# A change to a kernel

A Trainium2 kernel in raw Bass. Each change is traced through the code before it is run; then its result is given, and at the end why.

## The inputs

From the reference program:

~~~python
D_MODEL = 2048
BATCH = 1
SEQ = 256
DEPTH = 2
HEAD_DIM = 64
BLOCK = 128
GROUP_WIDTH = D_MODEL // 4
MIX_WIDTH = 4 * GROUP_WIDTH
ROPE_THETA = 10000.0
NEG_INF = -1e30
LN_EPS = 1e-5
RMS_EPS = 1e-5
A_HEADS = GROUP_WIDTH // HEAD_DIM
A_KV_HEADS = 2
SWA_WINDOW = 128
B_HEADS = GROUP_WIDTH // (2 * HEAD_DIM)
B_VDIM = 2 * HEAD_DIM
C_HEADS = GROUP_WIDTH // HEAD_DIM
DILATION_PAIRS = ((128, 1), (512, 4), (2048, 16))
D_HEADS = GROUP_WIDTH // HEAD_DIM
IDX_HEADS = 8
IDX_DIM = 64
DSA_TOPK_MAX = 256
PEER_HEADS = 8
PEER_TOPK = 16
N_KEYS = 128
N_EXPERTS = N_KEYS * N_KEYS
PEER_QDIM = 256
PEER_HALF = PEER_QDIM // 2
PEER_BLOCK = 128
ALPHA = (2 * DEPTH) ** 0.25
BETA = (8 * DEPTH) ** -0.25
VALUE_SLOTS = (2, 5, 8, 11)
IN_WIDTH = sum(IN_SPLITS)
kernel_name = 'hybrid_headgroup_swa_diff_dilated_dsa_peer_deepnorm'
_drawn_inputs = setup_inputs
def setup_inputs(seed: int = 0) -> dict:
    key = jax.random.key(seed)
    ks = jax.random.split(key, 14)
    f = jnp.float32
    offsets = np.concatenate([[0], np.cumsum(IN_SPLITS)])
    col_scale = np.ones((IN_WIDTH,), np.float32)
    for slot in VALUE_SLOTS:
        col_scale[offsets[slot]:offsets[slot + 1]] = BETA
    x = jax.random.normal(ks[0], (BATCH, SEQ, D_MODEL), f)
    w_in = jax.random.normal(ks[1], (DEPTH, D_MODEL, IN_WIDTH), f) * (D_MODEL ** -0.5) * jnp.asarray(col_scale)
    attn_sinks = 0.5 * jax.random.normal(ks[2], (DEPTH, A_HEADS), f)
    diff_lambda = 0.1 * jax.random.normal(ks[3], (DEPTH, 4, HEAD_DIM), f)
    diff_norm_g = 1.0 + 0.02 * jax.random.normal(ks[4], (DEPTH, B_VDIM), f)
    w_out = jax.random.normal(ks[5], (DEPTH, MIX_WIDTH, D_MODEL), f) * (MIX_WIDTH ** -0.5) * BETA
    ln1_g = 1.0 + 0.02 * jax.random.normal(ks[6], (DEPTH, D_MODEL), f)
    ln1_b = 0.02 * jax.random.normal(ks[7], (DEPTH, D_MODEL), f)
    peer_wq = jax.random.normal(ks[8], (DEPTH, D_MODEL, PEER_HEADS * PEER_QDIM), f) * (D_MODEL ** -0.5)
    peer_keys = jax.random.normal(ks[9], (DEPTH, PEER_HEADS, 2, N_KEYS, PEER_HALF), f) * (PEER_HALF ** -0.5)
    peer_u = jax.random.normal(ks[10], (DEPTH, N_EXPERTS, D_MODEL), f) * (D_MODEL ** -0.5)
    peer_v = jax.random.normal(ks[11], (DEPTH, N_EXPERTS, D_MODEL), f) * BETA * (PEER_HEADS ** -0.5)
    ln2_g = 1.0 + 0.02 * jax.random.normal(ks[12], (DEPTH, D_MODEL), f)
    ln2_b = 0.02 * jax.random.normal(ks[13], (DEPTH, D_MODEL), f)
    return {'x': x, 'w_in': w_in, 'attn_sinks': attn_sinks, 'diff_lambda': diff_lambda,
            'diff_norm_g': diff_norm_g, 'w_out': w_out, 'ln1_g': ln1_g, 'ln1_b': ln1_b,
            'peer_wq': peer_wq, 'peer_keys': peer_keys, 'peer_u': peer_u, 'peer_v': peer_v,
            'ln2_g': ln2_g, 'ln2_b': ln2_b}
def setup_inputs(seed=0):
    import zlib
    import numpy as np
    out = dict(_drawn_inputs(seed))
    spreads = {}
    factors = {'attn_sinks': 8.0, 'diff_lambda': 5.29, 'diff_norm_g': 7.636}
    for name, (base, spread) in spreads.items():
        noise = np.random.default_rng([zlib.crc32(name.encode()), seed]).standard_normal(out[name].shape)
        drawn = base * np.exp(spread * noise) if base else spread * noise
        out[name] = __import__('jax').numpy.asarray(drawn.astype(out[name].dtype))
    for name, factor in factors.items():
        out[name] = (out[name] * factor).astype(out[name].dtype)
    return out
~~~

## The kernel

This version passes the check below. Parts that the changes do not touch are left out, as marked.

~~~python
from contextlib import ExitStack
import math
import numpy as np
import concourse.bass as bass
from concourse import mybir
F32 = mybir.dt.float32
F32R = mybir.dt.float32r
U32 = mybir.dt.uint32
ALU = mybir.AluOpType
ACT = mybir.ActivationFunctionType
AX = mybir.AxisListType.X
P = 128
DEPTH, D, L = 2, 2048, 256
NB = L // P
DC = D // P
W = 512
HD = 64
# ... lines 18 to 20 left out
NRAW, NSPLIT = 4, 4
BODY = 2 * NRAW
# ... lines 23 to 26 left out
SCALE = HD ** -0.5
# ... lines 28 to 30 left out
NE = NKEY * NKEY
G_AQ, G_BQ, G_BK, G_CQ, G_CK, G_DQ, G_IQ, G_MIX, G_BV, G_CV = range(10)
NG_IN = 10
KC = HT // W
HPG = DC // KC
NT = NE // P
N_IN, N_OUT, N_WQ, N_U, N_V = NG_IN * HPG, D // W * HPG, D // W * HPG, 2 * NT, 2 * NT
AT_IN = 0
AT_OUT = AT_IN + N_IN
AT_WQ = AT_OUT + N_OUT
AT_U = AT_WQ + N_WQ
AT_V = AT_U + N_U
N_HALVES = AT_V + N_V
# ... lines 44 to 62 left out
def score_operands(kind, h, part):
# ... lines 64 to 66 left out
        return PAIR["bq"] + h, PAIR["bk"] + h, part
    if kind == "C":
# ... lines 69 to 75 stand in the diff
    g_dram = nc.dram_tensor("gelu_scratch", [NKEY, P, L], F32, kind="Internal").ap()
    with ExitStack() as ctx:
        def sb(name, shape, dt=F32):
            return ctx.enter_context(nc.sbuf_tensor(name, shape, dt))
        x = sb("x", [P, NB, D])
        xh = sb("xh", [P, DC, L], F32R)
        xl = sb("xl", [P, DC, L], F32R)
# ... lines 83 to 86 left out
        scr = sb("scr", [P, 4096])
        ident = sb("ident", [P, P])
        iota_k = sb("iota_k", [P, NKEY])
        par = sb("par", [P, 8 + 128 + 4])
        st = sb("st", [P, 4, N_ITEMS])
        small = sb("small", [P, 80])
# ... lines 93 to 98 stand in the diff
        key_now = sb("key_now", [P, 2, NKEY])
        cand = sb("cand", [P, PK * PK])
# ... lines 101 to 109 left out
        lay_b = par[:, 136:140]
# ... lines 111 to 118 left out
        qk_t, at = region(0, 32, L)
        vals, at = region(at, NB, V_END)
        mixed, at = region(at, NB, D)
        bias_causal, at = region(at, L)
        bias_swa, at = region(at, L)
        bias_dil, at = region(at, L)
        count_dil, at = region(at, L)
        trig, at = region(at, NB, 2, HD)
        lamp_b, at = region(at, 4 * HD)
        assert at <= 16384
        ln_gb, at = region(0, 2, D)
        q_t, at = region(at, 2 * PH, L)
        keys_sb, at = region(at, 2 * PH, NKEY)
        assert at <= 16384
        gates = arena[:, :].rearrange("p (i t) -> p i t", t=P)
# ... lines 134 to 139 stand in the diff
        relu = [scr[:, 2048 + i * L:2048 + (i + 1) * L] for i in range(2)]
        iscore = [scr[:, 2560 + b * L:2560 + (b + 1) * L] for b in range(NB)]
# ... lines 142 to 157 left out
        bank = [ctx.enter_context(nc.psum_tensor(f"bank{i}", [P, W], F32)) for i in range(8)]
        first_sem = ctx.enter_context(nc.semaphore("setup_loaded"))
        first_in = [ctx.enter_context(nc.semaphore(f"first_in{i}")) for i in range(NRAW)]
        sems = []
        def sem(name):
            s = ctx.enter_context(nc.semaphore(name))
            sems.append(s)
            return s
        raw_in = [sem(f"raw_in{i}") for i in range(NRAW)]
        hi_done, lo_done, half_used = sem("hi_done"), sem("lo_done"), sem("half_used")
        par_in, mask_in = sem("par_in"), sem("mask_in")
        turned, turn_hi, turn_lo = sem("turned"), sem("turn_hi"), sem("turn_lo")
# ... lines 170 to 173 left out
        exp_done, sink_exp = sem("exp_done"), sem("sink_exp")
        mixed_probs, p_turned, p_stored = sem("mixed_probs"), sem("p_turned"), sem("p_stored")
        pv_done, head_out = sem("pv_done"), sem("head_out")
        rms_sum, rms_root, rms_scaled, mixed_done = sem("rms_sum"), sem("rms_root"), sem("rms_scaled"), sem("mixed_done")
# ... lines 178 to 185 stand in the diff
        gate_arg, gate_exp, routed = sem("gate_arg"), sem("gate_exp"), sem("routed")
        route_step = sem("route_step")
        sel_turned, sel_stored = sem("sel_turned"), sem("sel_stored")
# ... lines 189 to 194 left out
        prod_done, ah_done, al_done = sem("prod_done"), sem("ah_done"), sem("al_done")
        y_done = sem("y_done")
        dve_step = sem("dve_step")
        with nc.Block() as block:
            @block.sync
            def _(sp):
                sp.dma_start(x[:], x_in).then_inc(first_sem, 16)
                sp.dma_start(ident[:], eye).then_inc(first_sem, 16)
                sp.dma_start(iota_k[:], iota.partition_broadcast(P)).then_inc(first_sem, 16)
# ... lines 204 to 209 stand in the diff
                if len(t.shape) == 2:
                    return s
                names = [f"d{i}" for i in range(len(t.shape) - 1)]
                return s.rearrange(f"a {' '.join(names)} -> (a {names[0]}) {' '.join(names[1:])}")
            with nc.Block() as block:
                @block.sync
                def _(sp):
# ... lines 217 to 219 left out
                    def tiles(t):
                        def src(m):
# ... lines 222 to 227 left out
                    sp.dma_start(sinks_b, sinks[bass.ds(layer, 1)].partition_broadcast(P)).then_inc(par_in, 16)
                    sp.dma_start(lamp_b, lamp[bass.ds(layer, 1)].partition_broadcast(P)).then_inc(par_in, 16)
# ... lines 230 to 235 stand in the diff
                    sp.dma_start(count_dil, masks[3]).then_inc(mask_in, 16)
                    stream(w_in, AT_IN, N_IN, 1)
# ... lines 238 to 274 left out
                            load(tiles(v_t), AT_V, i, j)
                    with sp.Fori(1, 12) as i:
# ... lines 277 to 282 stand in the diff
                        sp.wait_ge(lo_done, N_HALVES - BODY + 2 * j + 2)
                        sp.dma_start(raw[j][:], w_in[bass.ds((layer + 1) % DEPTH, 1), j].rearrange("a p n -> (a p) n")
# ... lines 285 to 319 stand in the diff
                            pe.wait_ge(qk_stored, g * NB + (b + 1 - NB))
                        for j in range(4):
                            last = pe.transpose(bank[4 + b][:, j * P:(j + 1) * P], rt[b][:, j * P:(j + 1) * P], ident[:])
# ... lines 323 to 339 stand in the diff
                        in_group(i * 2 + 1, 1, i * 2)
                    in_group(6, 0, 5)
# ... lines 342 to 344 left out
                    def indexer_scores(k):
                        b, h = k // 8, k % 8
                        K = (b + 1) * P
# ... lines 348 to 353 left out
                    def scores(u):
                        kind, h, b, items = UNITS[u]
                        K = (b + 1) * P
# ... lines 357 to 398 left out
                    for u in range(n_units + 1):
# ... lines 400 to 403 left out
                        if u >= 1:
                            values(u - 1)
# ... lines 406 to 424 stand in the diff
                                for c4 in range(KC):
                                    c = kc * KC + c4
# ... lines 427 to 482 left out
                                    gate_step(i * 4 + (b * STEPS + j // 2), j // 2 % 2)
                    for j in range(BODY):
# ... lines 485 to 493 stand in the diff
                            pe.matmul(y, a_h, vl, start=False, stop=False)
                            last = pe.matmul(y, a_l, vh, start=False, stop=stop)
                        return last
# ... lines 497 to 509 left out
                            gather(i, j)
# ... lines 511 to 522 stand in the diff
                        if at == AT_IN and isinstance(i, int) and i == 0:
                            act.wait_ge(first_in[j // 2], layer * 16 + 16)
                        else:
                            act.wait_ge(raw_in[j // 2], i * 16 + at // BODY * 16)
                        if not first:
# ... lines 528 to 538 stand in the diff
                                       bank[4 + b][:].rearrange("p (a b) -> p a b", a=4), ACT.Copy).then_inc(qk_stored, 1)
                    def store_v(g, at):
                        act.wait_ge(half_used, AT_IN + HPG * (g + 1))
                        for b in range(NB):
                            act.activation(vals[:, b, at:at + W], bank[2 * (g % 2) + b][:], ACT.Copy).then_inc(v_stored, 1)
                    def store_q_group(g):
# ... lines 545 to 553 stand in the diff
                                split_hi(AT_IN, g, kc)
                            if (g, kc) == (2, 0):
# ... lines 556 to 562 left out
                    def indexer_relu(k):
                        K = (k // 8 + 1) * P
# ... lines 565 to 568 left out
                    def exps(u):
                        kind, h, b, items = UNITS[u]
                        K = (b + 1) * P
                        for n in items:
# ... lines 573 to 577 left out
                            if kind == "A":
                                act.activation(small[:, 16 + n:17 + n], sinks_b[:, h:h + 1], ACT.Exp,
                                               bias=st[:, 1, n:n + 1]).then_inc(sink_exp, 1)
# ... lines 581 to 583 left out
                    for u in range(n_units):
                        if u + 1 < n_units:
                            exps(u + 1)
                        K = (UNITS[u][2] + 1) * P
# ... lines 588 to 593 left out
                        if u == AT_ROOT:
                            act.wait_ge(rms_sum, 8)
                            act.activation(small[:, 48:56], small[:, 40:48], ACT.Sqrt, bias=lay_b[:, 2:3],
# ... lines 597 to 617 stand in the diff
                            store_q_group(m // BODY - 1)
                    for j in range(NSPLIT - 1):
# ... lines 620 to 682 left out
                    def second_body(i, j, last=False):
                        if j % 2 == 0 and not (last and j + 2 >= BODY):
                            act.wait_ge(half_used, i * BODY + (AT_V + j))
                            a_high(i + (j // 2 + 1) // NRAW, (j // 2 + 1) % NRAW)
# ... lines 687 to 700 stand in the diff
                            if g:
# ... lines 702 to 710 left out
                    def first_keys(s, p, first=False):
                        if not first:
                            pool.wait_ge(gate_mm, s - 1)
                        pool.tensor_copy(key_cols[p], sel_t[:, 0, bass.ds(s * TG, TG)]).then_inc(cols_done, 1)
                        pool.wait_ge(cols_done, 1)
                        for t in range(TG):
# ... lines 717 to 731 stand in the diff
                            pool.tensor_copy(key_now[:], key_s[b][:, bass.ds(h * 2, 2), :]).then_inc(key_copied, 1)
# ... lines 733 to 741 left out
                        first_keys(b * STEPS + 1, 1, first=(b == 0))
# ... lines 743 to 749 stand in the diff
                    def mark(ins):
                        step[0] += 1
                        ins.then_inc(dve_step, 1)
                        return step[0]
                    def own(n):
                        dve.wait_ge(dve_step, n)
                    def split_lo(at, i, j):
# ... lines 757 to 769 stand in the diff
                            dve.wait_ge(roped, g * NB + (b + 1 - NB))
                        src = bank[2 * parity(g) + b][:, 0:heads * HD].rearrange("p (h e) -> p h e", e=HD)
# ... lines 772 to 777 left out
                        return dve.tensor_tensor(r[:, :, HALF:HD], src[:, :, 0:HALF], sin[:, :, HALF:HD], ALU.mult
# ... lines 779 to 787 stand in the diff
                    dve.tensor_tensor_reduce(out=lamp_b[:, 2 * HD:3 * HD], in0=lamp_b[:, 2 * HD:3 * HD], in1=lamp_b[:, 3 * HD:4 * HD],
                                             scale=1.0, scalar=0.0, op0=ALU.mult, op1=ALU.add,
                                             accum_out=small[:, 1:2]).then_inc(lam_sum, 2)
# ... lines 791 to 822 left out
                    def indexer_add(k):
                        b, h = k // 8, k % 8
                        K = (b + 1) * P
# ... lines 826 to 854 left out
                    def row_max(u):
                        kind, h, b, items = UNITS[u]
                        K = (b + 1) * P
# ... lines 858 to 885 left out
                    def finish_probs(u, n):
                        kind, h, b, items = UNITS[u]
                        K = (b + 1) * P
# ... lines 889 to 932 left out
                    for u in range(n_units + 2):
# ... lines 934 to 954 left out
                        if u - 2 in SPLIT_UNITS:
                            split_lo(AT_OUT, 0, SPLIT_UNITS.index(u - 2))
# ... lines 957 to 1000 stand in the diff
                    for m in range(NSPLIT, N_OUT):
# ... lines 1002 to 1013 stand in the diff
                    def route_body(i, b, h):
                        done = [0]
# ... lines 1016 to 1128 left out
                    def second_body(i, last=False):
                        for j in range(BODY):
# ... lines 1131 to 1135 left out
                            ahead = j + NSPLIT
                            if not last or ahead < BODY:
                                split_lo(AT_V, i + ahead // BODY, ahead % BODY)
# ... lines 1139 to 1160 stand in the diff
def _masks():
    q, k = np.arange(P)[:, None] + P, np.arange(2 * P)[None, :]
# ... lines 1163 to 1178 left out
def kernel(x, w_in, attn_sinks, diff_lambda, diff_norm_g, w_out, ln1_g, ln1_b, peer_wq, peer_keys, peer_u, peer_v,
# ... lines 1180 to 1183 left out
        np.asarray(a) for a in (x, w_in, w_out, peer_wq, peer_keys, peer_u, peer_v))
# ... lines 1185 to 1189 left out
    arrays = {
# ... lines 1191 to 1193 left out
        "wq": _row_tiles(peer_wq),
        "keys": peer_keys.reshape(DEPTH, 2 * PH, NKEY, P).transpose(0, 3, 1, 2),
# ... lines 1196 to 1201 stand in the diff
        "layer_consts": np.array([[v, 1.0 - v, EPS, 0.0] for v in lam_init], np.float32),
        "rope": _rope(),
# ... lines 1204 to 1215 left out
~~~

## The check

Each version is built for the chip and then run in the instruction-level simulator with its race detector on. The run must end, and the outputs must be finite and agree with the reference within bounds. A version can fail by a data race, a semaphore race, a deadlock, NaN or inf, wrong values, a read of memory that it has not written, or a refusal by the build. The simulator fills memory that was never written with NaN and refuses most reads of bytes that still belong to an earlier tile.

## Change 1, to the kernel above

~~~diff
--- before.py
+++ after.py
@@ -69,7 +69,7 @@
         return PAIR["cq"] + h // 2, PAIR["ck"] + h // 2, h % 2
     return PAIR["dq"] + h // 2, PAIR["dk"], h % 2
 def build(nc, x_in, w_in, w_out, wq, keys, u_t, v_t, ln, sinks, lamp, subg, layer_consts,
-          rope, masks, eye, iota, out):
+          rope, masks, eye, iota, ln_cols, out):
     UNITS, N_ITEMS = units()
     n_units = len(UNITS)
     a_dram = nc.dram_tensor("gates_scratch", [NKEY, P, P], F32, kind="Internal").ap()
@@ -93,6 +93,7 @@
         key_cols = [small[:, 64 + i * 4:68 + i * 4] for i in range(2)]
         stats = sb("stats", [P, NB, 4, 6])
         norm = sb("norm", [P, NB, 5])
+        cols_1, cols_2 = sb("cols_1", [P, 2, DC]), sb("cols_2", [P, 2, DC])
         sel = sb("sel", [P, 3, NB, NSEL])
         sel_t = sb("sel_t", [P, 3, L])
         gelu_out = [sb(f"gelu_out{i}", [P, L]) for i in range(2)]
@@ -134,6 +135,7 @@
         ra = [scr[:, b * W:(b + 1) * W] for b in range(NB)]
         rb = [scr[:, 1024 + b * W:1024 + (b + 1) * W] for b in range(NB)]
         rt = [scr[:, 2048 + b * W:2048 + (b + 1) * W] for b in range(NB)]
+        turn_f = [scr[:, i * 2 * L:(i + 1) * 2 * L] for i in range(2)]
         masked = [scr[:, i * L:(i + 1) * L] for i in range(2)]
         probs = [scr[:, 512 + i * L:512 + (i + 1) * L] for i in range(4)]
         probs_t = [scr[:, 1536 + i * L:1536 + (i + 1) * L] for i in range(2)]
@@ -178,8 +180,9 @@
         lam_sum, lam_exp = sem("lam_sum"), sem("lam_exp")
         out_evac = sem("out_evac")
         ln_in, ln_var, ln_root, ln_factors = sem("ln_in"), sem("ln_var"), sem("ln_root"), sem("ln_factors")
-        ln_normed, ln_scaled = sem("ln_normed"), sem("ln_scaled")
-        ln_done, ln_done_pool, ln_done_last = sem("ln_done"), sem("ln_done_pool"), sem("ln_done_last")
+        normed_act, normed_dve = sem("normed_act"), sem("normed_dve")
+        turn_full, b0_done, ln_scaled, residual_ready = sem("turn_full"), sem("b0_done"), sem("ln_scaled"), sem("residual_ready")
+        cols_in = sem("cols_in")
         keys_in, q_group, q_stored = sem("keys_in"), sem("q_group"), sem("q_stored")
         keyed, keys_stored = sem("keyed"), sem("keys_stored")
         key_copied, key_read = sem("key_copied"), sem("key_read")
@@ -204,6 +207,12 @@
                 for j in range(NRAW):
                     sp.dma_start(raw[j][:], w_in[0, j]).then_inc(first_in[j], 16)
                 sp.wait_ge(first_sem, 48)
+            @block.gpsimd
+            def _(pool):
+                pool.memset(ln_gb[:, 0, :], 1.0)
+                pool.memset(ln_gb[:, 1, :], 0.0)
+                pool.memset(cols_2[:, 0, :], 1.0)
+                pool.memset(cols_2[:, 1, :], 0.0)
         with nc.Fori(0, DEPTH) as layer:
             def of_layer(t):
                 s = t[bass.ds(layer, 1)]
@@ -230,6 +239,7 @@
                     sp.dma_start(subg_b, subg[bass.ds(layer, 1)].partition_broadcast(P)).then_inc(par_in, 16)
                     sp.dma_start(lay_b, layer_consts[bass.ds(layer, 1)].partition_broadcast(P)).then_inc(par_in, 16)
                     sp.dma_start(trig.rearrange("p a b c -> p (a b c)"), rope).then_inc(par_in, 16)
+                    sp.dma_start(cols_1[:], ln_cols[bass.ds(layer, 1), 0].rearrange("a p c n -> (a p) c n")).then_inc(cols_in, 16)
                     sp.dma_start(bias_causal, masks[0]).then_inc(mask_in, 16)
                     sp.dma_start(bias_swa, masks[1]).then_inc(mask_in, 16)
                     sp.dma_start(bias_dil, masks[2]).then_inc(mask_in, 16)
@@ -277,6 +287,7 @@
                         second(i)
                     sp.dma_start(ln_gb, ln[bass.ds(layer, 1), 1:2].rearrange("a b c n -> (a b) (c n)").partition_broadcast(P)
                                  ).then_inc(ln_in, 16)
+                    sp.dma_start(cols_2[:], ln_cols[bass.ds(layer, 1), 1].rearrange("a p c n -> (a p) c n")).then_inc(cols_in, 16)
                     with sp.Fori(12, NT // NRAW) as i:
                         second(i)
                     for j in range(NRAW):
@@ -285,35 +296,40 @@
                                      ).then_inc(first_in[j], 16)
                 @block.tensor
                 def _(pe):
-                    def turn(r, src):
-                        for k in range(DC // 2):
-                            n = r * (DC // 2) + k
-                            if n >= 4:
-                                pe.wait_ge(turn_lo, n - 3)
-                            if r == 2 and k % 2 == 0:
-                                q = k // 2
-                                pe.wait_ge(ln_done, q + 1)
-                                if q < 2:
-                                    pe.wait_ge(ln_done_pool, q + 1)
-                                else:
-                                    pe.wait_ge(ln_done_last, q - 1)
-                            for c in (2 * k, 2 * k + 1):
-                                for b in range(NB):
-                                    last = pe.transpose(bank[4 + k % 4][:, (c % 2) * L + b * P:(c % 2) * L + (b + 1) * P],
-                                                        src[:, b, c * P:(c + 1) * P], ident[:])
-                            last.then_inc(turned, 1)
-                    def tokens_by_half(n, j, kc, banks, first_c, last_c, width=W):
+                    def turn_step(r, src, k):
+                        n = r * (DC // 2) + k
+                        if n >= 4:
+                            pe.wait_ge(turn_lo, n - 3)
+                        if r == 2 and k % 4 == 0:
+                            pe.wait_ge(normed_act, D // W + k // 4 + 1)
+                        elif r == 2 and k % 2 == 0:
+                            pe.wait_ge(normed_dve, k // 4 + 1)
+                        for c in (2 * k, 2 * k + 1):
+                            for b in range(NB):
+                                last = pe.transpose(bank[4 + k % 4][:, (c % 2) * L + b * P:(c % 2) * L + (b + 1) * P],
+                                                    src[:, b, c * P:(c + 1) * P], ident[:])
+                        last.then_inc(turned, 1)
+                    def turned_for(r, src, kc):
+                        if kc == 0:
+                            turn_step(r, src, 0)
+                            turn_step(r, src, 1)
+                        elif kc + 1 < DC // 2:
+                            turn_step(r, src, kc + 1)
+                        pe.wait_ge(turn_lo, r * (DC // 2) + kc + 1)
+                    def tokens_by_half(n, j, kc, banks, first_c, last_c, width=W, blocks=range(NB), release=True):
                         pe.wait_ge(lo_done, n + 1)
                         for c4 in range(KC):
                             c = kc * KC + c4
-                            for b in range(NB):
+                            for b in blocks:
                                 st_h, st_l = xh[:, c, b * P:(b + 1) * P], xl[:, c, b * P:(b + 1) * P]
                                 mh = hi[j % NSPLIT][:, c4 * W:c4 * W + width]
                                 ml = lo[j % NSPLIT][:, c4 * W:c4 * W + width]
                                 pe.matmul(banks[b][:, 0:width], st_h, mh, start=(c == first_c), stop=False)
                                 pe.matmul(banks[b][:, 0:width], st_h, ml, start=False, stop=False)
                                 last = pe.matmul(banks[b][:, 0:width], st_l, mh, start=False, stop=(c == last_c))
-                        last.then_inc(half_used, 1)
+                        if release:
+                            last.then_inc(half_used, 1)
+                        return last
                     def turn_rope(g, b):
                         pe.wait_ge(roped, g * NB + (b + 1))
                         if b_free_known(g):
@@ -323,17 +339,17 @@
                         last.then_inc(rope_turned, 1)
                     def b_free_known(g):
                         return not (isinstance(g, int) and g == 0)
-                    def in_group(g, par_, prev, free=True, width=W):
+                    def in_group(g, par_, prev, free=True, width=W, first=False):
                         banks = [bank[2 * par_], bank[2 * par_ + 1]]
                         if free:
                             pe.wait_ge(rope_evac, g * NB - NB)
                         for kc in range(HPG):
+                            if first:
+                                turned_for(0, x, kc)
                             tokens_by_half(g * HPG + (AT_IN + kc), kc, kc, banks, 0, DC - 1, width)
                             if prev is not None and kc in (2, 3):
                                 turn_rope(prev, kc - 2)
-                    turn(0, x)
-                    pe.wait_ge(turn_lo, 8)
-                    in_group(0, 0, None, free=False)
+                    in_group(0, 0, None, free=False, first=True)
                     in_group(1, 1, 0, free=False)
                     with pe.Fori(1, 3) as i:
                         in_group(i * 2, 0, i * 2 - 1)
@@ -406,19 +422,27 @@
                         if u < N_IHEADS:
                             indexer_scores(u)
                     pe.wait_ge(mixed_done, 1)
-                    turn(1, mixed)
-                    pe.wait_ge(turn_lo, 16)
+                    def out_half(g, kc, **only):
+                        return tokens_by_half(AT_OUT + g * HPG + kc, kc, kc, [bank[2 * (g % 2)], bank[2 * (g % 2) + 1]], 0, DC - 1,
+                                              **only)
                     for g in range(D // W):
                         if g >= 2:
                             pe.wait_ge(out_evac, NB * (g - 1))
-                        for kc in range(HPG):
-                            tokens_by_half(AT_OUT + g * HPG + kc, kc, kc, [bank[2 * (g % 2)], bank[2 * (g % 2) + 1]], 0, DC - 1)
-                    turn(2, x)
-                    pe.wait_ge(turn_lo, 24)
+                        for kc in range(HPG - NSPLIT if g == D // W - 1 else HPG):
+                            if g == 0:
+                                turned_for(1, mixed, kc)
+                            out_half(g, kc)
+                    for kc in range(HPG - NSPLIT, HPG):
+                        last = out_half(D // W - 1, kc, blocks=(0,), release=False)
+                    last.then_inc(b0_done, 1)
+                    for kc in range(HPG - NSPLIT, HPG):
+                        out_half(D // W - 1, kc, blocks=(1,))
                     for g in range(D // W):
                         if g >= 2:
                             pe.wait_ge(q_stored, 4 * (g - 1))
                         for kc in range(HPG):
+                            if g == 0:
+                                turned_for(2, x, kc)
                             pe.wait_ge(lo_done, AT_WQ + g * HPG + kc + 1)
                             for j in range(4):
                                 q_bank = bank[4 * (g % 2) + j][:, 0:L]
@@ -485,9 +509,9 @@
                         hidden(4 * quarter - 1, j)
                         if j in LAST_STEPS:
                             gate_step(2 * STEPS - 4 + j // 2, j // 2 % 2)
-                    def products(b, j, slot, start=False, stop=False):
+                    def products(b, j, slot, start=False, stop=False, qs=(0, 1)):
                         a_h, a_l = ah[slot][:, b * P:(b + 1) * P], al[slot][:, b * P:(b + 1) * P]
-                        for q in range(2):
+                        for q in qs:
                             y = bank[4 * b + 2 * (j % 2) + q][:]
                             vh, vl = hi[j % NSPLIT][:, q * W:(q + 1) * W], lo[j % NSPLIT][:, q * W:(q + 1) * W]
                             pe.matmul(y, a_h, vh, start=start, stop=False)
@@ -511,12 +535,12 @@
                     for j in range(BODY - 4):
                         gather(N_V // BODY - 1, j)
                     for b in range(NB):
-                        for j in range(BODY - 4, BODY):
-                            pe.wait_ge(lo_done, N_HALVES - BODY + j + 1)
-                            pe.wait_ge(al_done, NT - NRAW + j // 2 + 1)
-                            last = products(b, j, j // 2 % 2, stop=j >= BODY - 2)
-                            if j >= BODY - 2:
-                                last.then_inc(y_done, 1)
+                        for q in range(D // W):
+                            for j in (BODY - 4 + q // 2, BODY - 2 + q // 2):
+                                pe.wait_ge(lo_done, N_HALVES - BODY + j + 1)
+                                pe.wait_ge(al_done, NT - NRAW + j // 2 + 1)
+                                last = products(b, j, j // 2 % 2, stop=j >= BODY - 2, qs=(q % 2,))
+                            last.then_inc(y_done, 1)
                 @block.scalar
                 def _(act):
                     def split_hi(at, i, j, first=False):
@@ -528,11 +552,17 @@
                             act.wait_ge(half_used, i * BODY + (at + j + 1 - NSPLIT))
                         half = raw[j // 2][:, (j % 2) * HT:(j % 2 + 1) * HT]
                         act.activation(hi[j % NSPLIT][:], half, ACT.Copy).then_inc(hi_done, 1)
-                    def turn_high(r):
-                        for k in range(DC // 2):
-                            act.wait_ge(turned, r * (DC // 2) + k + 1)
-                            act.activation(xh[:, 2 * k:2 * k + 2, :].rearrange("p a b -> p (a b)"), bank[4 + k % 4][:],
+                    def turn_high(r, k):
+                        act.wait_ge(turned, r * (DC // 2) + k + 1)
+                        if r == 1:
+                            act.activation(xh[:, 2 * k:2 * k + 2, :], bank[4 + k % 4][:].rearrange("p (a b) -> p a b", a=2),
                                            ACT.Copy).then_inc(turn_hi, 1)
+                            return
+                        cols = cols_1 if r else cols_2
+                        for c in (2 * k, 2 * k + 1):
+                            last = act.activation(xh[:, c, :], bank[4 + k % 4][:, c % 2 * L:(c % 2 + 1) * L], ACT.Identity,
+                                                  bias=cols[:, 1, c:c + 1], scale=cols[:, 0, c:c + 1])
+                        last.then_inc(turn_hi, 1)
                     def store_qk(g, b):
                         act.wait_ge(rope_turned, NB * g + b + 1)
                         act.activation(qk_t[:, 4 * g:4 * g + 4, b * P:(b + 1) * P],
@@ -545,9 +575,10 @@
                         act.wait_ge(half_used, AT_WQ + HPG * (g + 1))
                         for j in range(4):
                             act.activation(q_t[:, 4 * g + j, :], bank[4 * (g % 2) + j][:, 0:L], ACT.Copy).then_inc(q_stored, 1)
-                    turn_high(0)
-                    for j in range(NSPLIT):
-                        split_hi(AT_IN, 0, j, first=True)
+                    for k in range(DC // 2):
+                        if k < NSPLIT:
+                            split_hi(AT_IN, 0, k, first=True)
+                        turn_high(0, k)
                     for g in range(NG_IN):
                         for kc in range(HPG):
                             if g or kc >= NSPLIT:
@@ -597,21 +628,32 @@
                                            scale=1.0 / (2 * HD)).then_inc(rms_root, 1)
                         if u in SPLIT_UNITS:
                             split_hi(AT_OUT, 0, SPLIT_UNITS.index(u))
-                    turn_high(1)
+                    for k in range(DC // 2):
+                        turn_high(1, k)
+                    act.activation(small[:, 48:49], lay_b[:, 2:3], ACT.Sqrt)
                     for m in range(NSPLIT, N_OUT):
                         split_hi(AT_OUT, m // BODY, m % BODY)
-                    for j in range(NSPLIT):
-                        split_hi(AT_WQ, 0, j)
-                    def layer_norm(k):
-                        for b in range(NB):
-                            act.wait_ge(ln_var, k * NB + b + 1)
-                            act.activation(norm[:, b, 2:3], norm[:, b, 1:2], ACT.Sqrt, bias=lay_b[:, 2:3]).then_inc(ln_root, 1)
-                        act.wait_ge(ln_factors, k + 1)
-                        for q in range(2):
-                            cols = x[:, 1, q * W:(q + 1) * W]
-                            act.activation(cols, cols, ACT.Identity, bias=norm[:, 1, 4:5], scale=norm[:, 1, 3:4]).then_inc(ln_normed, 1)
-                    layer_norm(0)
-                    turn_high(2)
+                    def root(k, b):
+                        act.wait_ge(ln_var, k * NB + b + 1)
+                        act.activation(norm[:, b, 2:3], norm[:, b, 1:2], ACT.Sqrt, bias=lay_b[:, 2:3]).then_inc(ln_root, 1)
+                    def normalize(k, b, qs):
+                        act.wait_ge(ln_factors, k * NB + b + 1)
+                        for q in qs:
+                            cols = x[:, b, q * W:(q + 1) * W]
+                            act.activation(cols, cols, ACT.Identity, bias=norm[:, b, 4:5], scale=norm[:, b, 3:4]).then_inc(normed_act, 1)
+                    split_hi(AT_WQ, 0, 0)
+                    root(0, 0)
+                    split_hi(AT_WQ, 0, 1)
+                    normalize(0, 0, range(D // W))
+                    root(0, 1)
+                    normalize(0, 1, (0, 2))
+                    act.wait_ge(cols_in, 16)
+                    turn_high(2, 0)
+                    split_hi(AT_WQ, 0, 2)
+                    turn_high(2, 1)
+                    split_hi(AT_WQ, 0, 3)
+                    for k in range(2, DC // 2):
+                        turn_high(2, k)
                     for m in range(NSPLIT, N_WQ):
                         split_hi(AT_WQ, m // BODY, m % BODY)
                         if m >= BODY and m % BODY == NSPLIT - 1:
@@ -687,14 +729,33 @@
                         ahead = j + NSPLIT
                         if not last or ahead < BODY:
                             split_hi(AT_V, i + ahead // BODY, ahead % BODY)
+                    act.activation(small[:, 48:49], lay_b[:, 2:3], ACT.Sqrt)
                     with act.Fori(0, N_V // BODY - 1) as i:
                         for j in range(BODY):
                             second_body(i, j)
                     for j in range(BODY):
                         second_body(N_V // BODY - 1, j, last=True)
-                    layer_norm(1)
+                    root(1, 0)
+                    normalize(1, 0, range(D // W))
+                    root(1, 1)
+                    normalize(1, 1, (0, 2))
                 @block.gpsimd
                 def _(pool):
+                    def affine(k):
+                        pool.wait_ge(turn_lo, k * DC + DC // 2)
+                        if k:
+                            pool.wait_ge(ln_in, 16)
+                        for n in range(NB * D // W + 1):
+                            if n < NB * D // W:
+                                q, b = n // NB, n % NB
+                                cols = x[:, b, q * W:(q + 1) * W]
+                                pool.tensor_tensor(cols, cols, ln_gb[:, 0, q * W:(q + 1) * W], ALU.mult).then_inc(ln_scaled, 1)
+                            if n:
+                                q, b = (n - 1) // NB, (n - 1) % NB
+                                cols = x[:, b, q * W:(q + 1) * W]
+                                pool.wait_ge(ln_scaled, NB * D // W * k + n)
+                                pool.tensor_tensor(cols, cols, ln_gb[:, 1, q * W:(q + 1) * W], ALU.add).then_inc(residual_ready, 1)
+                    affine(0)
                     for g in range(8):
                         for b in range(NB):
                             pool.wait_ge(rope_parts, NB * g + b + 1)
@@ -717,15 +778,7 @@
                             last = pool.tensor_scalar(oh1[p][:, t, :], iota_k[:], key_cols[p][:, t:t + 1], None, ALU.is_equal)
                         last.then_inc(oh1_done, 1)
                         pool.sem_clear(cols_done)
-                    def layer_norm(k):
-                        pool.wait_ge(ln_in, 16 * (k + 1))
-                        for q in range(2):
-                            cols = x[:, 1, q * W:(q + 1) * W]
-                            pool.wait_ge(ln_normed, 2 * k + q + 1)
-                            pool.tensor_tensor(cols, cols, ln_gb[:, 0, q * W:(q + 1) * W], ALU.mult).then_inc(ln_scaled, 1)
-                            pool.wait_ge(ln_scaled, 2 * k + q + 1)
-                            pool.tensor_tensor(cols, cols, ln_gb[:, 1, q * W:(q + 1) * W], ALU.add).then_inc(ln_done_pool, 1)
-                    layer_norm(0)
+                    affine(1)
                     pool.wait_ge(keys_stored, 8)
                     for b in range(NB):
                         def copy_keys(h):
@@ -743,7 +796,8 @@
                         with pool.Fori(1, STEPS // 2) as i:
                             first_keys(i * 2 + b * STEPS, 0)
                             first_keys(i * 2 + (b * STEPS + 1), 1)
-                    layer_norm(1)
+                    pool.wait_ge(ln_in, 32)
+                    pool.wait_ge(cols_in, 32)
                 @block.vector
                 def _(dve):
                     step = [0]
@@ -757,13 +811,20 @@
                         dve.wait_ge(hi_done, i * BODY + (at + j + 1))
                         half = raw[j // 2][:, (j % 2) * HT:(j % 2 + 1) * HT]
                         dve.tensor_tensor(lo[j % NSPLIT][:], half, hi[j % NSPLIT][:].bitcast(F32), ALU.subtract).then_inc(lo_done, 1)
-                    def turn_low(r):
-                        for k in range(DC // 2):
-                            dve.wait_ge(turn_hi, r * (DC // 2) + k + 1)
-                            two = slice(2 * k, 2 * k + 2)
-                            dve.tensor_tensor(xl[:, two, :].rearrange("p a b -> p (a b)"), bank[4 + k % 4][:],
-                                              xh[:, two, :].rearrange("p a b -> p (a b)").bitcast(F32),
-                                              ALU.subtract).then_inc(turn_lo, 1)
+                    def turn_low(r, k):
+                        dve.wait_ge(turn_hi, r * (DC // 2) + k + 1)
+                        two = slice(2 * k, 2 * k + 2)
+                        full = bank[4 + k % 4]
+                        if r != 1:
+                            cols = cols_1 if r else cols_2
+                            for c in (2 * k, 2 * k + 1):
+                                at = slice(c % 2 * L, (c % 2 + 1) * L)
+                                last = dve.tensor_scalar(turn_f[k % 2][:, at], full[:, at], cols[:, 0, c:c + 1], cols[:, 1, c:c + 1],
+                                                         ALU.mult, ALU.add)
+                            own(mark(last))
+                            full = turn_f[k % 2]
+                        dve.tensor_tensor(xl[:, two, :], full[:].rearrange("p (a b) -> p a b", a=2), xh[:, two, :].bitcast(F32),
+                                          ALU.subtract).then_inc(turn_lo, 1)
                     def rotate(g, b, heads=8, first=False):
                         dve.wait_ge(half_used, g * HPG + (AT_IN + HPG))
                         if not first:
@@ -779,9 +840,10 @@
                                                  ).then_inc(rope_parts, 1)
                     def parity(g):
                         return g % 2 if isinstance(g, int) else g.par
-                    turn_low(0)
-                    for j in range(NSPLIT):
-                        split_lo(AT_IN, 0, j)
+                    for k in range(DC // 2):
+                        if k < NSPLIT:
+                            split_lo(AT_IN, 0, k)
+                        turn_low(0, k)
                     dve.wait_ge(par_in, 16 * 5)
                     mark(dve.tensor_tensor_reduce(out=lamp_b[:, 0:HD], in0=lamp_b[:, 0:HD], in1=lamp_b[:, HD:2 * HD], scale=1.0,
                                                   scalar=0.0, op0=ALU.mult, op1=ALU.add, accum_out=small[:, 0:1]))
@@ -957,44 +1019,34 @@
                     dve.wait_ge(head_out, n_units)
                     dve.wait_ge(rms_scaled, 8)
                     dve.sem_inc(mixed_done, 1)
-                    turn_low(1)
-                    def onto_residual(b, q, src):
+                    for k in range(DC // 2):
+                        turn_low(1, k)
+                    def onto_residual(k, b, q, src):
+                        dve.wait_ge(residual_ready, NB * D // W * k + NB * q + b + 1)
                         cols = x[:, b, q * W:(q + 1) * W]
                         return mark(dve.scalar_tensor_tensor(out=cols, in0=cols, scalar=ALPHA, in1=src, op0=ALU.mult, op1=ALU.add))
                     def moments(b, q, n):
                         own(n)
                         return mark(dve.bn_stats(stats[:, b, q, :], x[:, b, q * W:(q + 1) * W]))
-                    def layer_norm(k, n):
+                    def spread(b, n):
                         own(n)
-                        for b in range(NB):
-                            dve.bn_aggr(norm[:, b, 0:2], stats[:, b, :, :].rearrange("p q s -> p (q s)")).then_inc(ln_var, 1)
-                        for b in (1, 0):
-                            dve.wait_ge(ln_root, k * NB + b + 1)
-                            own(mark(dve.reciprocal(norm[:, b, 3:4], norm[:, b, 2:3])))
-                            if b == 1:
-                                dve.scalar_tensor_tensor(out=norm[:, b, 4:5], in0=norm[:, b, 0:1], scalar=-1.0, in1=norm[:, b, 3:4],
-                                                         op0=ALU.mult, op1=ALU.mult).then_inc(ln_factors, 1)
-                        dve.wait_ge(ln_in, 16 * (k + 1))
-                        def center(b, q):
+                        dve.bn_aggr(norm[:, b, 0:2], stats[:, b, :, :].rearrange("p q s -> p (q s)")).then_inc(ln_var, 1)
+                    def factors(k, b):
+                        dve.wait_ge(ln_root, k * NB + b + 1)
+                        own(mark(dve.reciprocal(norm[:, b, 3:4], norm[:, b, 2:3])))
+                        dve.scalar_tensor_tensor(out=norm[:, b, 4:5], in0=norm[:, b, 0:1], scalar=-1.0, in1=norm[:, b, 3:4],
+                                                 op0=ALU.mult, op1=ALU.mult).then_inc(ln_factors, 1)
+                    def normalize(b, qs):
+                        for q in qs:
                             cols = x[:, b, q * W:(q + 1) * W]
-                            return mark(dve.scalar_tensor_tensor(out=cols, in0=cols, scalar=norm[:, b, 0:1],
-                                                                 in1=ln_gb[:, 0, q * W:(q + 1) * W], op0=ALU.subtract, op1=ALU.mult))
-                        pieces = [(0, 0), (0, 1), (0, 2), (1, 2), (0, 3), (1, 3)]
-                        n = center(*pieces[0])
-                        for at, (b, q) in enumerate(pieces):
-                            ahead = center(*pieces[at + 1]) if at + 1 < len(pieces) else None
-                            own(n)
-                            cols = x[:, b, q * W:(q + 1) * W]
-                            dve.scalar_tensor_tensor(out=cols, in0=cols, scalar=norm[:, b, 3:4], in1=ln_gb[:, 1, q * W:(q + 1) * W],
-                                                     op0=ALU.mult, op1=ALU.add).then_inc(ln_done_last if b else ln_done, 1)
-                            n = ahead
-                    def take_out_group(g):
-                        dve.wait_ge(half_used, AT_OUT + HPG * (g + 1))
-                        n = []
-                        for b in range(NB):
-                            n.append(onto_residual(b, g, bank[2 * (g % 2) + b][:]))
-                        for b in range(NB):
-                            last = moments(b, g, n[b])
+                            dve.tensor_scalar(cols, cols, norm[:, b, 0:1], norm[:, b, 3:4], ALU.subtract, ALU.mult
+                                              ).then_inc(normed_dve, 1)
+                    def take_out_group(g, blocks=range(NB)):
+                        if g < D // W - 1:
+                            dve.wait_ge(half_used, AT_OUT + HPG * (g + 1))
+                        n = [onto_residual(0, b, g, bank[2 * (g % 2) + b][:]) for b in blocks]
+                        for b, done in zip(blocks, n):
+                            last = moments(b, g, done)
                             if g < 2:
                                 dve.sem_inc(out_evac, 1)
                         return last
@@ -1002,12 +1054,21 @@
                         split_lo(AT_OUT, m // BODY, m % BODY)
                         if m >= BODY and m % BODY == NSPLIT - 1:
                             take_out_group(m // BODY - 1)
-                    for j in range(NSPLIT - 1):
-                        split_lo(AT_WQ, 0, j)
-                    layer_norm(0, take_out_group(3))
-                    split_lo(AT_WQ, 0, NSPLIT - 1)
-                    turn_low(2)
-                    for m in range(NSPLIT, N_WQ):
+                    dve.wait_ge(b0_done, 1)
+                    spread(0, take_out_group(3, (0,)))
+                    split_lo(AT_WQ, 0, 0)
+                    factors(0, 0)
+                    split_lo(AT_WQ, 0, 1)
+                    dve.wait_ge(half_used, AT_OUT + N_OUT)
+                    spread(1, take_out_group(3, (1,)))
+                    factors(0, 1)
+                    normalize(1, (1, 3))
+                    dve.wait_ge(cols_in, 16)
+                    for k in range(DC // 2):
+                        turn_low(2, k)
+                        if k in (2, 3, 5, 6):
+                            split_lo(AT_WQ, 0, {2: 2, 3: 3, 5: 4, 6: 5}[k])
+                    for m in range(6, N_WQ):
                         split_lo(AT_WQ, m // BODY, m % BODY)
                     for j in range(NSPLIT):
                         split_lo(AT_U, 0, j)
@@ -1139,22 +1200,39 @@
                     with dve.Fori(0, N_V // BODY - 1) as i:
                         second_body(i)
                     second_body(N_V // BODY - 1, last=True)
-                    pending = []
                     for b in range(NB):
-                        for q in range(4):
-                            dve.wait_ge(y_done, 2 * b + q // 2 + 1)
-                            pending.append((b, q, onto_residual(b, q, bank[4 * b + q][:])))
-                            if len(pending) > 1:
-                                moments(*pending.pop(0))
-                    layer_norm(1, moments(*pending.pop(0)))
+                        for q in range(D // W):
+                            dve.wait_ge(y_done, b * (D // W) + q + 1)
+                            n = moments(b, q, onto_residual(1, b, q, bank[4 * b + q][:]))
+                        spread(b, n)
+                        if b:
+                            factors(1, 0)
+                            factors(1, 1)
+                    normalize(1, (1, 3))
             nc.all_engine_barrier()
             nc.gpsimd.sem_clear(range(sems[0].num, sems[-1].num + 1))
             nc.all_engine_barrier()
         with nc.Block() as block:
+            @block.vector
+            def _(dve):
+                blocks = [(b, q) for b in range(NB) for q in range(D // W)]
+                for n in range(len(blocks) + 1):
+                    if n < len(blocks):
+                        b, q = blocks[n]
+                        cols = x[:, b, q * W:(q + 1) * W]
+                        dve.tensor_tensor(cols, cols, ln_gb[:, 0, q * W:(q + 1) * W], ALU.mult).then_inc(ln_scaled, 1)
+                    if n:
+                        b, q = blocks[n - 1]
+                        cols = x[:, b, q * W:(q + 1) * W]
+                        dve.wait_ge(ln_scaled, n)
+                        dve.tensor_tensor(cols, cols, ln_gb[:, 1, q * W:(q + 1) * W], ALU.add).then_inc(residual_ready, 1)
             @block.sync
             def _(sp):
-                sp.dma_start(out, x[:]).then_inc(first_sem, 16)
-                sp.wait_ge(first_sem, 48 + 16)
+                for b in range(NB):
+                    for q in range(D // W):
+                        sp.wait_ge(residual_ready, b * (D // W) + q + 1)
+                        sp.dma_start(out[:, b, q * W:(q + 1) * W], x[:, b, q * W:(q + 1) * W]).then_inc(first_sem, 16)
+                sp.wait_ge(first_sem, 48 + 16 * NB * D // W)
                 for s in first_in:
                     sp.wait_ge(s, 16 * (DEPTH + 1))
 _SPLITS = (512, 128, 128, 512, 512, 512, 512, 512, 512, 512, 64, 64, 512, 64, 8)
@@ -1196,6 +1274,8 @@
         "u_t": peer_u.reshape(DEPTH, NKEY, NKEY, DC, P).transpose(0, 2, 4, 3, 1).reshape(DEPTH, NKEY, P, DC * NKEY),
         "v_t": peer_v.reshape(DEPTH, NKEY, NKEY, D).transpose(0, 2, 1, 3),
         "ln": np.stack([np.stack([ln1_g, ln1_b], 1), np.stack([ln2_g, ln2_b], 1)], 1),
+        "ln_cols": np.stack([np.stack([ln1_g, ln1_b], 1), np.stack([ln2_g, ln2_b], 1)], 1
+                            ).reshape(DEPTH, 2, 2, DC, P).transpose(0, 1, 4, 2, 3),
         "sinks": np.asarray(attn_sinks),
         "lamp": np.asarray(diff_lambda).reshape(DEPTH, 4 * HD),
         "subg": np.asarray(diff_norm_g),
~~~

### Trace

1. The hunks, in order.
 - `build` takes `ln_cols`. New SBUF `cols_1`, `cols_2` [P,2,16] fp32, and views `turn_f` over scr[0:1024].
 - `ln_normed` and the three `ln_done*` go. `normed_act`, `normed_dve`, `turn_full`, `b0_done`, `residual_ready`, `cols_in` arrive.
 - Setup: Pool memsets `ln_gb` and `cols_2`. SP loads `cols_1` early in the layer and `cols_2` late.
 - PE: `turn` becomes `turn_step`/`turned_for`, interleaved with the half-matmuls of group 0 for r = 0, 1, 2. `tokens_by_half` gains `blocks` and `release`; the last out group is cut by block.
 - PE: `products` gains `qs`, and `y_done` counts 8.
 - ACT: `turn_high(r, k)` applies the gains; the loops that call it and `split_hi` are reordered; the norms become `root`/`normalize`.
 - Pool: `affine(k)` replaces `layer_norm`.
 - DVE: `turn_low(r, k)`, its loops, and the norms change.
 - After the layers: DVE applies the last gain and bias, SP stores in eight pieces. The host adds `ln_cols`.

2. Sizes. The tail `products` use `hi[...][:, q * W:(q + 1) * W]` for q in 0..1, and each expert tile of 2048 columns is two halves. So HT = 1024, KC = 2, HPG = 8, and DC // 2 = 8. Half kc therefore consumes chunks 2kc and 2kc+1, which turn step kc produces. `NRAW, NSPLIT = 4, 4` and BODY = 8. The new SBUF is 256 bytes per partition.

3. First bytes of the new names. For layer 0, `cols_2` and `ln_gb` come from the Pool memsets of the setup block, and x from a DMA that `sp.wait_ge(first_sem, 48)` covers. `cols_1` is first read for r = 2, after `act.wait_ge(cols_in, 16)` and the same wait on DVE. `cols_2` in layer 1 is covered by `pool.wait_ge(cols_in, 32)` before the barrier. Nothing is read unwritten here.

4. Operands. ACT Identity takes [P,1] fp32 scale and bias, which the Trainium skill's ScalarE page allows as per-partition pointers. The DVE `tensor_scalar` has one PSUM tensor input, two fp32 pointer scalars and an SBUF output; the vector page asks that two such scalars share a dtype, and they do. `own(mark(last))` stands between the write of `turn_f` and its read. Legal.

5. Does the interleaving order PE against ACT and DVE at r = 0? PE in `in_group(0, 0, None, free=False, first=True)`:
 - kc=0: turn steps 0 and 1 (`turned` reaches 2), wait `turn_lo` 1, then half 0 waits `lo_done` 1.
 - kc=1: step 2, `turn_lo` 2, `lo_done` 2.
 - kc=2: step 3, `turn_lo` 3, `lo_done` 3.
 - kc=3: step 4 (`turned` 5), `turn_lo` 4, `lo_done` 4.
 - kc=4: step 5 (`turned` 6), `turn_lo` 5, then `pe.wait_ge(lo_done, n + 1)` with n = 4, so `lo_done` 5.
 - kc=5 would issue step 6 (`turned` 7), but only behind half 4.

6. ACT at the same time: `for k in range(DC // 2): if k < NSPLIT: split_hi(AT_IN, 0, k, first=True)`, then `turn_high(0, k)`. It gives four splits (`hi_done` 4) and turn_high 0 to 5 (`turn_hi` 6). At k=6 it stands at `act.wait_ge(turned, r * (DC // 2) + k + 1)`, that is `turned` 7. The split of half 4 sits in the following `for g in range(NG_IN)` loop, under `if g or kc >= NSPLIT`, which ACT reaches only after turn_high(0, 7).

7. DVE: its loop does `split_lo(AT_IN, 0, k)` for k < 4 (`lo_done` 4), and turn_low 0 to 5 (`turn_lo` 6). At k=6 it waits `turn_hi` 7. A fifth `lo_done` would be a split after this loop, and would itself need `hi_done` 5.

8. Can anything break that ring? `lo_done` is raised in `split_lo`, on DVE alone among the printed lines, and DVE is stopped at k=6. `turned` is raised only in `turn_step` on PE, in program order behind the wait for `lo_done` 5. PE needs half 4; half 4 needs ACT and DVE to leave their loops; those loops need turn step 6; step 6 is behind half 4. The lookahead is one step, because `turned_for` issues kc + 1. The complete loops of the three engines are printed at this place, so no left-out line can supply the count. The old order issued all eight turns before any half, which is why it had no such ring.

9. Might a slot release let ACT pass? Halves 0 to 3 do raise `half_used` to 4, which is what the split of half 4 wants. ACT, however, is at a `turned` wait earlier in its stream, so the free slot does not help. The finding stands: all three engines stop in layer 0 at the first group.

10. The same shape at r = 1: PE at kc=4 wants `lo_done` AT_OUT + 5, with `turned` at 14. ACT runs `turn_high(1, k)` for all k before `for m in range(NSPLIT, N_OUT)`, and stops at `turned` 15. At r = 2, ACT's `for k in range(2, DC // 2)` stands before the split m = 4, while DVE wants that split after turn_low(2, 5). Both would also lock.

11. The remaining places, briefly.
 - `normed_act`: ACT gives 4 for block 0, then 5 (q=0) and 6 (q=2). PE waits 5 at k=0 and 6 at k=4, and `normed_dve` 1 and 2 at k=2 and 6. Matches.
 - `residual_ready`: Pool counts 8k + 2q + b + 1, and DVE waits the same.
 - Last out group: block 0 finishes in bank 2 before `b0_done`, block 1 in bank 3 after. DVE reads bank 2 while PE writes bank 3, which are different banks.
 - `y_done`: eight increments, against the wait `b * (D // W) + q + 1`. Matches.
 - `affine(0)` reads `ln_gb`, which shares the arena with `qk_t`. The store to `qk_t` follows `roped`, which Pool raises after `affine(0)` in its queue.
 - Final store: `residual_ready` counts in the order b, q on both sides.

12. Weighing. The lock of steps 5 to 8 holds on every schedule and is met before `affine(0)`, whose `turn_lo` 8 is never reached, so no later race or value can come first. A build refusal is the only earlier candidate, and none was found in the new operands. Forecast: the run hangs at half 4 of the first input group, with PE at `lo_done` 5, ACT at `turned` 7 and DVE at `turn_hi` 7.

Verdict before the run: it deadlocks (chance of passing: 4 in 100).

### Result

The version deadlocked.

~~~text
DeadlockException: Deadlock detected!
simulate(): machine quiescent with 65 timeline(s) still parked — deadlock:
  core 0 I-11024: parked on SemWait { wait: SyncWait { sync_type: semaphore, id: 110, ant_name: Some("lo_done"), wait_mode: sem_ge_reg, wait_value: None, wait_reg: Some("SP_tmp_162") }, receive_overhead_ns: 0 }
  core 0 I-6154: parked on SemWait { wait: SyncWait { sync_type: semaphore, id: 114, ant_name: Some("turned"), wait_mode: sem_ge_imm, wait_value: Some(7), wait_reg: None }, receive_overhead_ns: 8 }
  core 0 I-8057: parked on SemWait { wait: SyncWait { sync_type: semaphore, id: 116, ant_name: Some("turn_lo"), wait_mode: sem_ge_imm, wait_value: Some(8), wait_reg: None }, receive_overhead_ns: 35 }
[cut]
~~~

## Trying a fix

Steps 5 to 8 found this ring, with steps 9 and 10 supporting it. I-6154 is ACT at `turned` 7, I-8057 is Pool's `affine(0)` at `turn_lo` 8, and I-11024 is SP at a register-held `lo_done`. The message is cut before PE's and DVE's waits.

~~~diff
--- before.py
+++ after.py
@@ -311,9 +311,7 @@
                         last.then_inc(turned, 1)
                     def turned_for(r, src, kc):
-                        if kc == 0:
-                            turn_step(r, src, 0)
-                            turn_step(r, src, 1)
-                        elif kc + 1 < DC // 2:
-                            turn_step(r, src, kc + 1)
+                        if kc < NSPLIT:
+                            turn_step(r, src, 2 * kc)
+                            turn_step(r, src, 2 * kc + 1)
                         pe.wait_ge(turn_lo, r * (DC // 2) + kc + 1)
                     def tokens_by_half(n, j, kc, banks, first_c, last_c, width=W, blocks=range(NB), release=True):
~~~

PE now issues all eight turns by half 3, inside the four halves that ACT and DVE split without needing later turns. The furthest step waits for `turn_lo` 4, 12 or 20, which DVE reaches first at each r. At r = 2, `split_lo` of half 4 then finds ACT past `turn_high(2, 7)`. Banks remain guarded by `n - 3`, and no space is added. The main risk is a fault in the reordered norms or left-out lines that the early hang concealed. Chance of passing: 77 in 100.

The patched version passed the check.

The pass confirms that the ring is gone and that no second fault shows in the simulator; the patched version was not run on a chip. The patch cures the fault: a split still waits for its count, and turns still run between halves 0 to 3. It gives up the turns between later halves. All three rounds call `turned_for`, so no other place needs mending, though r = 1 and r = 2 were not tested alone. That halves 0 to 3 are split ahead of r = 1 rests on `SPLIT_UNITS`, whose definition is left out.

## Why change 1 failed

The rule comes from the code: a wait cannot be met when its increment lies behind another wait of the same ring. Before the change, `turn` issued all eight steps of a round ahead of its first half, so no turn stood behind a `lo_done` wait of that round. A chip would hang too (not run): the Trainium skill's page on debugging hangs lists unsatisfiable semaphore waits as a cause.

The trace in hindsight. The forecast was right, by the real cause, and steps 5 to 8 decided it. Step 9 is false in "which is what the split of half 4 wants": its wait is `at + j + 1 - NSPLIT` = 0 + 4 + 1 - 4 = 1, not 4. Its conclusion survives. In step 11, the claim that Pool raises `roped` rests on left-out lines. The locks of step 10 at r = 1 and r = 2 were not reached in the failing version; the patched version lacks them, because `turned_for` issues all eight steps by kc=3 there too. Step 12 goes too far in calling a build refusal the only earlier candidate: the setup block and turn steps 0 to 5 run before the hang, so a race or an unwritten read there could also have come first. The pass bears out what steps 3, 4 and 11 conclude, in the simulator only.

To carry over. When producer steps are interleaved with consumers on one queue, compare the lookahead with how many buffers the other engines fill before their own loops end: here four splits needed all eight turns issued before half 4.
